# A change to a kernel

A Trainium2 kernel in raw Bass. Each change is traced through the code before it is run; then its result is given, and at the end why.

## The inputs

From the reference program:

~~~python
D_MODEL = 1024
BATCH = 1
SEQ = 1024
DEPTH = 1
DEC_BATCH = 1
DEC_SEQ = 256
PAST_LEN = 128
GRID_W = 64
BLOCK = 128
WINDOW = 128
ROPE_THETA = 10000.0
EPS = 1e-6
NEG_INF = -1e30
A_HEADS = 16
A_KV = 4
A_HD = 64
A_Q = A_HEADS * A_HD
A_KVW = A_KV * A_HD
B_HEADS = 8
B_KV = 2
B_HD = 128
B_Q = B_HEADS * B_HD
B_KVW = B_KV * B_HD
IN_COLS = A_Q + 2 * A_KVW + B_Q + 2 * B_KVW
IN_SPLITS = (A_Q, A_Q + A_KVW, A_Q + 2 * A_KVW, A_Q + 2 * A_KVW + B_Q, A_Q + 2 * A_KVW + B_Q + B_KVW)
N_BRANCH = 2
PK_HEADS = 8
N_KEYS = 128
N_EXPERTS = N_KEYS * N_KEYS
PK_DIM = 256
PK_HALF = PK_DIM // 2
PK_TOPK = 16
PEER_CHUNK = 128
kernel_name = 'hybrid_window_axial_peer_encoder'
_drawn_inputs = setup_inputs
def setup_inputs(seed: int = 0) -> dict:
    key = jax.random.key(seed)
    ks = jax.random.split(key, 20)
    f32 = jnp.float32
    D = D_MODEL
    def nrm(k, shape, scale):
        return jax.random.normal(k, shape, f32) * scale
    return {
        'x_prompt': nrm(ks[0], (BATCH, SEQ, D), 1.0),
        'x_sample': nrm(ks[1], (DEC_BATCH, DEC_SEQ, D), 1.0),
        'g_mix': 1.0 + nrm(ks[2], (DEPTH, D), 0.02),
        'w_in': nrm(ks[3], (DEPTH, D, IN_COLS), D ** -0.5),
        'w_gate': nrm(ks[4], (DEPTH, D, N_BRANCH * D), D ** -0.5),
        'b_gate': nrm(ks[5], (DEPTH, N_BRANCH * D), 0.02),
        'sink': nrm(ks[6], (DEPTH, A_HEADS), 0.5),
        'q_norm_g': 1.0 + nrm(ks[7], (DEPTH, B_HD), 0.02),
        'k_norm_g': 1.0 + nrm(ks[8], (DEPTH, B_HD), 0.02),
        'w_oa': nrm(ks[9], (DEPTH, A_Q, D), A_Q ** -0.5),
        'w_ob': nrm(ks[10], (DEPTH, B_Q, D), B_Q ** -0.5),
        'w_out': nrm(ks[11], (DEPTH, D, D), D ** -0.5),
        'g_ffn': 1.0 + nrm(ks[12], (DEPTH, D), 0.02),
        'w_query': nrm(ks[13], (DEPTH, D, PK_HEADS * PK_DIM), D ** -0.5),
        'sub_keys': nrm(ks[14], (DEPTH, PK_HEADS, 2, N_KEYS, PK_HALF), PK_HALF ** -0.5),
        'expert_u': nrm(ks[15], (DEPTH, N_EXPERTS, D), D ** -0.5),
        'expert_v': nrm(ks[16], (DEPTH, N_EXPERTS, D), PK_HEADS ** -0.5),
        'g_final': 1.0 + nrm(ks[17], (D,), 0.02),
    }
def setup_inputs(seed=0):
    import zlib
    import numpy as np
    out = dict(_drawn_inputs(seed))
    spreads = {}
    factors = {'g_mix': 4.646,
     'b_gate': 8.0,
     'sink': 8.0,
     'q_norm_g': 8.0,
     'k_norm_g': 8.0,
     'g_final': 8.251,
     'g_ffn': 8.0}
    for name, (base, spread) in spreads.items():
        noise = np.random.default_rng([zlib.crc32(name.encode()), seed]).standard_normal(out[name].shape)
        drawn = base * np.exp(spread * noise) if base else spread * noise
        out[name] = __import__('jax').numpy.asarray(drawn.astype(out[name].dtype))
    for name, factor in factors.items():
        out[name] = (out[name] * factor).astype(out[name].dtype)
    return out
~~~

## The kernel

This version passes the check below. Parts that the changes do not touch are left out, as marked.

~~~python
import concourse.bass as bass
from concourse import mybir
from contextlib import ExitStack
F32 = mybir.dt.float32
F32R = mybir.dt.float32r
BF16 = mybir.dt.bfloat16
I32 = mybir.dt.int32
U32 = mybir.dt.uint32
ALU = mybir.AluOpType
ACT = mybir.ActivationFunctionType
AXX = mybir.AxisListType.X
P = 128
D = 1024
KD = D // P
SAMPLE, PROMPT = 256, 1024
TOK = SAMPLE + PROMPT
NT = TOK // P
ST = SAMPLE // P
PT_ = PROMPT // P
AH, AKV, AD = 16, 4, 64
BH, BKV, BD = 8, 2, 128
A_SCALE = AD ** -0.5
B_SCALE = BD ** -0.5
QA, KA, VA, QB, KB, VB, GATE = 0, 1024, 1280, 1536, 2560, 2816, 3072
COLS = GATE + 2 * D
CW = 512
EPS = 1e-6
NEG = -1e30
ROPE_W = 2 * AD + 2 * BD
HEADS, KEYS, TOPK = 8, 128, 16
SLOTS = HEADS * TOPK
Q = 32
class Chain:
    def __init__(self, eng, sem):
        self.eng, self.sem = eng, sem
# ... lines 36 to 55 left out
    def sb(self, name, shape, dt=F32):
        return self.ctx.enter_context(self.nc.sbuf_tensor(f"{self.tag}_{name}", shape, dt))
    def ps(self, name, shape, dt=F32):
        return self.ctx.enter_context(self.nc.psum_tensor(f"{self.tag}_{name}", shape, dt))
    def sem(self, name):
        handle = self.nc.alloc_semaphore(name=f"{self.tag}_{name}")
        self.sems.append(handle)
        return handle
# ... lines 64 to 68 left out
NB_ = 10
CHUNKS = COLS // CW
ORDER = (2, 3, 4, 5, 0, 1, 6, 7, 8, 9)
CHUNKS_AHEAD = 3
class Hidden:
    def __init__(self, nc, m, kept, tile, experts, g_final, x2, out, ring):
        self.nc, self.experts, self.g_final, self.RING = nc, experts, g_final, ring
        rows = slice(tile * P, (tile + 1) * P)
# ... lines 77 to 90 left out
        for dst, src in zip((self.h, self.idx, self.g), self.kept):
# ... lines 92 to 153 left out
    def square_root(self, act):
        act.wait_ge(self.eps_set, 1)
        act.wait_ge(self.summed, 1)
        self.nc.scalar.activation(self.stat[:, 1:2], self.stat[:, 0:1], ACT.Sqrt, bias=self.eps[:],
                                  scale=1.0 / D).then_inc(self.root, 1)
class Plan:
    def __init__(self, first, count, places, group, lag):
        self.first, self.count, self.places, self.group, self.lag = first, count, places, group, lag
# ... lines 162 to 169 left out
    def at(self, place):
        lo, hi = place * self.total // self.places, (place + 1) * self.total // self.places
        return list(self.order())[lo:hi]
# ... lines 173 to 175 left out
    def added_by(self, place):
        done = list(self.order())[:(place + 1) * self.total // self.places]
# ... lines 178 to 189 left out
def phase_norm(nc, sems, tag, nt, x, g_mix, ident_d, ident, eps, const_ld, eps_set, hT, load_weights):
    with ExitStack() as ctx:
# ... lines 192 to 201 left out
        with nc.Block() as block:
            @block.sync
            def _(sp):
# ... lines 205 to 213 left out
            def _(act):
                act.wait_ge(eps_set, 1)
                def root(t):
                    act.wait_ge(sum_ready, t + 1)
                    nc.scalar.activation(rt[:, t % 2:t % 2 + 1], ss[:, t % 2:t % 2 + 1], ACT.Sqrt, bias=eps[:],
                                         scale=1.0 / D).then_inc(root_ready, 1)
# ... lines 220 to 227 left out
            def _(dve):
# ... lines 229 to 252 left out
            def _(pe):
# ... lines 254 to 261 left out
def phase_project(nc, sems, tag, nt, x, g_mix, w_all, ident_d, proj, rope, k_norm_g, state_d, given=None, bg=None):
    with ExitStack() as ctx:
        m = Mem(nc, ctx, sems, tag)
        NL, RB, SIDES = (CHUNKS_AHEAD, 1, 1) if bg else (6, 2, 2)
        hT, w = given or (m.sb("hT", [P, KD, nt * P]), m.sb("w", [P, NL, KD, CW]))
        THERE = NL if given else 0
        ident = m.sb("ident", [P, P])
        eps = m.sb("eps", [P, 1])
        const_ld, eps_set = m.sem("const_ld"), m.sem("eps_set")
        w_ld = [m.sem(f"w_ld{b}") for b in range(NL)]
        wv = w_all.rearrange("(k p) c -> p k c", p=P)
        def load_w(sp, c):
            at = ORDER[c] * CW
# ... lines 275 to 279 left out
        BQK = 1280
# ... lines 281 to 283 left out
        raw, tab = m.sb("raw", [P, RB, BQK + 256]), m.sb("tab", [P, RB, ROPE_W])
        ksq = m.sb("ksq", [P, BQK])
        kss, krt, rB = m.sb("kss", [P, NB_]), m.sb("krt", [P, NB_]), m.sb("rB", [P, nt, NB_])
# ... lines 287 to 294 left out
        kg_ld, pads_set, pads_stored = m.sem("kg_ld"), m.sem("pads_set"), m.sem("pads_stored")
# ... lines 296 to 299 left out
        kta_d, ktb_d, rb_d = state_d
# ... lines 301 to 307 left out
        with nc.Block() as block:
            @block.sync
            def _(sp):
# ... lines 311 to 318 left out
                for u in range(UNITS):
                    c, t = divmod(u, nt)
                    sp.wait_ge(staged[u % SIDES], u // SIDES + 1)
                    at = ORDER[c] * CW
# ... lines 323 to 329 left out
                    if (k := key_tile(u, -1)) is not None:
                        b, rows = k % RB, slice(k * P, (k + 1) * P)
# ... lines 332 to 360 left out
            def _(act):
                for u in range(UNITS):
# ... lines 363 to 373 left out
                    if (k := key_tile(u, 1)) is not None:
# ... lines 375 to 379 left out
                        nc.scalar.activation(krt[:], kss[:], ACT.Sqrt, bias=eps[:], scale=1.0 / BD).then_inc(krt_ready, 1)
# ... lines 381 to 389 left out
            def _(dve):
# ... lines 391 to 393 left out
                nc.vector.memset(kT[:, 0:KRA], 0.0).then_inc(pads_set, 1)
                for u in range(UNITS):
# ... lines 396 to 401 left out
                    if (k := key_tile(u, 1)) is not None:
# ... lines 403 to 406 left out
                        nc.vector.reduce_sum(kss[:], ksq[:].rearrange("p (h c) -> p h c", c=BD), AXX).then_inc(kss_ready, 1)
# ... lines 408 to 414 left out
                    if (k := key_tile(u, 2)) is not None:
                        b = k % RB
                        dve.wait_ge(krt_ready, k + 1)
                        nc.vector.reciprocal(rB[:, k, :], krt[:]).then_inc(rb_ready, 1)
# ... lines 419 to 421 left out
                        keys = raw[:, b, BH * BD:BQK].rearrange("p (h c) -> p h c", c=BD)
# ... lines 423 to 427 left out
                        rope_steps(nc.vector, link, kr[:, b, KRA:], kn[:], tmp[:],
                                   tab[:, b, 128:256], tab[:, b, 256:384], BKV, 2).then_inc(kr_ready, 1)
                        dve.wait_ge(kr_ready, k + 1)
            if bg:
                @block.gpsimd
                def _(pool):
                    bg.gather_upto(pool, SLOTS)
            @block.tensor
            def _(pe):
                for u in range(UNITS):
# ... lines 438 to 447 left out
                    if (n := key_tile(u, KEY_LAG)) is not None:
                        b = n % RB
                        if n == 0:
                            pe.wait_ge(const_ld, 32)
# ... lines 452 to 459 left out
def rope_steps(e, link, out, x, tmp, cos, sin, heads, sections):
    width = 64 * sections
    full = lambda ap: ap.rearrange("p (h c) -> p h c", c=width)
    e.tensor_tensor(full(out), full(x), cos.unsqueeze(1).to_broadcast([P, heads, width]), ALU.mult)
    for half in range(2):
        if sections == 1:
            cut = lambda ap, t: ap.rearrange("p (h t c) -> p h t c", t=2, c=32)[:, :, t, :]
            s = sin[:, half * 32:half * 32 + 32].unsqueeze(1).to_broadcast([P, heads, 32])
        else:
            cut = lambda ap, t: ap.rearrange("p (h s t c) -> p h s t c", s=sections, t=2, c=32)[:, :, :, t, :]
            s = sin.rearrange("p (s t c) -> p s t c", t=2, c=32)[:, :, half, :].unsqueeze(1).to_broadcast(
                [P, heads, sections, 32])
        last = e.tensor_tensor(cut(tmp, half), cut(x, 1 - half), s, ALU.mult)
    link(last)
    return e.tensor_tensor(out, out, tmp, ALU.add)
class Early:
    def __init__(self, nc, m, w):
        self.w0, self.ld, self.src = m.sb("w0", [P, KD, 512]), m.sem("ld"), w
    def load(self, sp):
        sp.dma_start(self.w0[:], self.src.rearrange("(k p) c -> p k c", p=P)[:, :, 0:512]).then_inc(self.ld, 16)
class Fills:
    def __init__(self, G, banks, hiding):
        self.number, self.engine, self.count = {}, [], []
        done = [0, 0]
        def add(name, side):
            self.number[name] = len(self.engine)
            done[side] += 1
            self.engine.append(side)
            self.count.append(done[side])
        for c in range(4):
            add(("q", 0, c), c % 2)
        for i in range(G):
# ... lines 492 to 510 stand in the diff
    def at(self, *name):
        return self.number[name]
    def side(self, *name):
        return self.engine[self.number[name]]
    def done(self, *name):
        return self.count[self.number[name]]
def phase_attend(nc, tag, nt, proj, rope, masks, sink, q_norm_g, ident_d, state_d, mixed, bg=None, slots=0, early=None):
    sems = []
    with ExitStack() as ctx:
        m = Mem(nc, ctx, sems, tag)
        G, KEYS_B = nt, nt * P
        BANKS = -(-nt // 4)
        SW = 3 * P + 1
# ... lines 524 to 542 stand in the diff
        t_full, t_free = m.sem("t_full"), [m.sem("t_free_act"), m.sem("t_free_dve")]
# ... lines 544 to 552 stand in the diff
            return (i + 1, 0) if i + 1 < G else None
        def hidden(i, n):
            return slots + PER * i + n
        def source(name):
            u = fills.at(*name)
            if name[0] == "q":
                return tb[:, u % 2, :].rearrange("p (h c) -> p h c", c=P)
            return tb[:, u % 2, 0:target(name).shape[-1]]
        def target(name):
            kind, i = name[0], name[1]
# ... lines 563 to 569 stand in the diff
        def empty(eng, copy, mine, name):
            if fills.side(*name) != mine:
                return
            kind, i = name[0], name[1]
            eng.wait_ge(t_full, fills.at(*name) + 1)
            if kind == "q" and i >= 2:
                eng.wait_ge(sa_full, BH * (i - 1))
                eng.wait_ge(sb_full, BH * (i - 1))
            if kind == "a" and BH * i + name[2] // 2:
                eng.wait_ge(values_a, BH * i + name[2] // 2)
            if kind == "b" and BH * i + name[2]:
                eng.wait_ge(values_b, BH * i + name[2])
            if kind == "o" and i:
                eng.wait_ge(ot_stored, 16 * i)
            copy(target(name), source(name)).then_inc(t_free[mine], 1)
        with nc.Block() as block:
            @block.sync
# ... lines 587 to 605 stand in the diff
                sp.wait_ge(q_ready, 1)
                sp.wait_ge(first_b_ready, 1)
                load(1)
                load_mask(1)
                for i in range(G):
                    if early and i == G - 4:
                        early.load(sp)
                    if i + 2 < G:
                        sp.wait_ge(q_ready, i + 2)
# ... lines 615 to 630 stand in the diff
                    if i:
                        pool.wait_ge(t_full, fills.at("q", i - 1, 3) + 1)
                    return rope_steps(nc.gpsimd, link, qr[:, 0:D], q[:, 0:D], qtmp[:], tab[:, b, 0:AD],
                                      tab[:, b, AD:2 * AD], AH, 1)
                def rope_b(i):
                    b = i % 2
                    three = lambda ap: ap.rearrange("p (h c) -> p h c", c=BD)
                    link(nc.gpsimd.tensor_tensor(three(qn[:]), three(q[:, D:]),
                                                 rB[:, i, 0:BH].unsqueeze(2).to_broadcast([P, BH, BD]), ALU.mult))
                    link(nc.gpsimd.tensor_tensor(three(qn[:]), three(qn[:]), qg[:].unsqueeze(1).to_broadcast([P, BH, BD]), ALU.mult))
                    rope_steps(nc.gpsimd, link, qr[:, D:], qn[:], qtmp[:], tab[:, b, 128:256], tab[:, b, 256:384],
                               BH, 2).then_inc(q_ready, 1)
# ... lines 643 to 649 stand in the diff
                    bg.gather_upto(pool, slots + bg.RING)
                for i in range(G):
                    if i + 1 < G:
                        link(rope_a(i + 1))
                        rope_b(i + 1)
                    if bg:
                        bg.gather_upto(pool, hidden(i, PER) + bg.RING)
            @block.scalar
            def _(act):
# ... lines 659 to 665 stand in the diff
                    act.wait_ge(nm_b, BH * i + g + 1)
                    nc.scalar.activation(prob_b[:], Sb[:, 0:KEYS_B], ACT.Exp, bias=nm[:, i % 2, h:h + 1], scale=B_SCALE,
                                         accum_out=rsum[:, i % 2, h:h + 1]).then_inc(prob_b_ready, 1)
                def move(*name):
                    empty(act, nc.scalar.copy, 0, name)
                for c in range(4):
                    move("q", 0, c)
                exp_a(0, 0)
                exp_b(0, 0)
                for i in range(G):
                    for g in range(BH):
# ... lines 677 to 682 stand in the diff
                            move("a", i, 2 * g + s)
                        if then and not bg:
                            exp_a(*then)
                        if then:
                            exp_b(*then)
                        for name in fills.others(i, g, G):
# ... lines 689 to 707 stand in the diff
                def max_b(i, g):
                    h = AH + g
# ... lines 710 to 727 stand in the diff
                    if not bg:
                        return
                    four, stage, n = place // 8 * 4, place // 4 % 2, place % 4
                    if stage == 0:
# ... lines 732 to 747 stand in the diff
                max_a(0, 0)
                max_b(0, 0)
                for i in range(G):
                    for g in range(BH):
                        then = after(i, g)
                        if then:
# ... lines 754 to 766 stand in the diff
                            move("a", i, 2 * g + s)
# ... lines 768 to 776 stand in the diff
                    u = fills.at(*name) - 2
                    if u >= 0:
                        pe.wait_ge(t_free[fills.engine[u]], fills.count[u])
                def moved(*name):
                    pe.wait_ge(t_free[fills.side(*name)], fills.done(*name))
                def turn(name, cells):
                    free(name)
                    bank = fills.at(*name) % 2
                    for t in range(cells.shape[-1] // P):
                        last = nc.tensor.transpose(tb[:, bank, t * P:(t + 1) * P], cells[:, t * P:(t + 1) * P], ident[:])
                    last.then_inc(t_full, 1)
                def queries(i, c):
                    if c == 0:
# ... lines 790 to 806 stand in the diff
                        moved("q", i, 2 + g // 4)
                    if BH * i + g:
                        pe.wait_ge(prob_b_ready, BH * i + g)
                    for c in range(0, KEYS_B, 512):
                        w = min(512, KEYS_B - c)
                        last = nc.tensor.matmul(Sb[:, c:c + w], qT[:, i % 2, 8 + g, :], kTB[:, g // 4, c:c + w],
                                                start=True, stop=True)
                    last.then_inc(sb_full, 1)
# ... lines 815 to 844 stand in the diff
                pe.wait_ge(state_ld, 32)
# ... lines 846 to 867 stand in the diff
    with ExitStack() as ctx:
        m = Mem(nc, ctx, sems, tag)
        ident = m.sb("ident", [P, P])
        early = early or Early(nc, m, w_oa)
# ... lines 872 to 874 left out
        bias = m.sb("bias", [P, 2 * D])
        mixT, gate, xt = m.sb("mixT", [P, 2, 2 * D]), m.sb("gate", [P, 2, 2 * D]), m.sb("xt", [P, D])
        part, merged, mT = m.sb("part", [P, 2, 512]), m.sb("merged", [P, D]), m.sb("mT", [P, D])
        Y, tb, Z = m.ps("Y", [P, 2, D]), m.ps("tb", [P, D]), m.ps("Z", [P, D])
# ... lines 879 to 885 left out
        plan = Plan(first, SLOTS - first, PLACES * G, 1, 1)
        def place(i, n):
            return n if i == 0 else 4 + PLACES * (i - 1) + n
        def turns(branch, transpose, project):
            branch(0, 0)
            branch(0, 1)
            for i in range(1, G + 1):
                if i < G:
                    branch(i, 0)
# ... lines 895 to 898 left out
        with nc.Block() as block:
            @block.sync
            def _(sp):
                def rows(i):
                    return slice(i * P, (i + 1) * P)
                def load_mix(i):
                    sp.dma_start(mixT[:, i % 2, :], mixed[rows(i), :]).then_inc(mix_ld[i % 2], 16)
                def load_gate(i):
                    sp.dma_start(gate[:, i % 2, :], proj[rows(i), GATE:]).then_inc(gate_ld[i % 2], 16)
                def load_x(i):
                    sp.dma_start(xt[:], x[rows(i), :]).then_inc(x_ld, 16)
# ... lines 910 to 912 left out
                for h in range(2):
                    for br, (dst, src) in enumerate(((wa, w_oa), (wb, w_ob))):
                        cols = slice(h * 512, h * 512 + 512)
                        if h + br:
                            sp.dma_start(dst[h][:], src.rearrange("(k p) c -> p k c", p=P)[:, :, cols]).then_inc(w_ld[h][br], 16)
                        if (h, br) == (0, 1):
                            load_gate(0)
                            sp.dma_start(bias[:], b_gate.broadcast_to([P, 2 * D])).then_inc(bias_ld, 16)
                sp.dma_start(ident[:], ident_d).then_inc(ident_ld, 16)
# ... lines 922 to 925 left out
                for i in range(G):
# ... lines 927 to 935 left out
                    sp.dma_start(x2[rows(i), :], xt[:]).then_inc(res_stored, 16)
# ... lines 937 to 943 left out
            def _(pool):
# ... lines 945 to 947 left out
                def add_bias(i):
                    pool.wait_ge(gate_ld[i % 2], 16 * (i // 2 + 1))
                    nc.gpsimd.tensor_tensor(gate[:, i % 2, :], gate[:, i % 2, :], bias[:], ALU.add).then_inc(biased, 1)
# ... lines 951 to 965 left out
            def _(act):
# ... lines 967 to 977 left out
                def spread(i):
                    act.wait_ge(m_transposed, i + 1)
                    nc.scalar.copy(mT[:], tb[:]).then_inc(mT_ready, 1)
# ... lines 981 to 985 left out
            def _(dve):
                def hide(i, n):
                    if bg:
                        plan.dve(bg, dve, place(i, n))
                def gates(i, h):
                    cols = slice(h * 512, h * 512 + 512)
# ... lines 992 to 1014 left out
            def _(pe):
                def branch(i, h):
# ... lines 1017 to 1028 left out
                def transpose(i):
                    if i == 0:
                        pe.wait_ge(ident_ld, 16)
                    pe.wait_ge(merged_ready, 2 * (i + 1))
                    if i:
                        pe.wait_ge(mT_ready, i)
                    for k in range(KD):
                        last = nc.tensor.transpose(tb[:, k * P:(k + 1) * P], merged[:, k * P:(k + 1) * P], ident[:])
                    last.then_inc(m_transposed, 1)
# ... lines 1038 to 1050 left out
def phase_query(nc, tag, x2, g_ffn, w_query, sub_keys, ident_d, iota_d, kept, x_next, g_mix, first_ds, hT_next, w_first):
    sems = []
    with ExitStack() as ctx:
        m = Mem(nc, ctx, sems, tag)
        B = ST
        assert B == 2 and PT_ == HEADS
        ident, iota, gffn, gmix = m.sb("ident", [P, P]), m.sb("iota", [P, TOPK]), m.sb("gffn", [P, D]), m.sb("gmix", [P, D])
        wq, keys = m.sb("wq", [P, 2, KD, 512]), m.sb("keys", [P, 2 * HEADS, KEYS])
# ... lines 1059 to 1062 left out
        qT = m.sb("qT", [P, 2, 2, B, P])
# ... lines 1064 to 1076 left out
        const_ld, gain_ld, mix_ld, ident_ld, eps_set = m.sem("const_ld"), m.sem("gain_ld"), m.sem("mix_ld"), m.sem("ident_ld"), m.sem("eps_set")
# ... lines 1078 to 1086 left out
        with nc.Block() as block:
            @block.sync
            def _(sp):
# ... lines 1090 to 1123 left out
            def _(pool):
                pool.wait_ge(mix_ld, 16)
                def scale(t):
                    x = xt[:, t % 2, :]
                    pool.wait_ge(scaled2, t + 1)
                    nc.gpsimd.tensor_scalar(x, x, stat2[:, 2, t:t + 1], None, ALU.mult).then_inc(normed2, 1)
                    pool.wait_ge(normed2, t + 1)
                    nc.gpsimd.tensor_tensor(x, x, gmix[:], ALU.mult).then_inc(ht_ready, 1)
# ... lines 1132 to 1134 left out
            def _(act):
# ... lines 1136 to 1175 left out
            def _(dve):
# ... lines 1177 to 1226 left out
                def invert(t):
                    dve.wait_ge(root2, t + 1)
                    nc.vector.reciprocal(stat2[:, 2, t:t + 1], stat2[:, 1, t:t + 1]).then_inc(scaled2, 1)
# ... lines 1230 to 1297 left out
GATHERED, DENSE = (0, 1, 2, 3, 4), (5, 6, 7)
NORM_ORDER = (0, 5, 6, 7, 1, 2, 3, 4)
# ... lines 1300 to 1305 left out
LEAD = 5
# ... lines 1307 to 1318 left out
        for _ in range(k):
# ... lines 1320 to 1352 left out
        on, first, every = self.on, DENSE[0], slice(0, HEADS)
# ... lines 1354 to 1379 left out
        done = 0
# ... lines 1381 to 1425 left out
        before, rest = self.e, len(GATHERED) * (STEPS + 1) - self.e
        cost = {"1": 5.2, "2": 3.5}
        whole = (EXPERT_CHUNKS - len(AHEAD)) * 4 * cost["1"] + EXPERT_CHUNKS * 6 * cost["2"]
        spent, last = 0.0, None
# ... lines 1430 to 1451 left out
def phase_mixed(nc, tag, x2, g_ffn, w_query, sub_keys, experts, u_turned, g_final, ident_d, iota_d, fold_d, unfold_d,
                scores_d, h_d, gates_d, acts_d, out):
    with ExitStack() as ctx:
# ... lines 1455 to 1458 left out
        NG, ND = len(GATHERED), len(DENSE)
        ident, iota = m.sb("ident", [P, P]), m.sb("iota", [P, P])
        gfin, keys, eps = m.sb("gfin", [P, D]), m.sb("keys", [P, 2 * HEADS, KEYS]), m.sb("eps", [P, 1])
# ... lines 1462 to 1482 left out
        qT = area[:, 12288:14336].rearrange("p (b v c) -> p b v c", b=2, v=2)
# ... lines 1484 to 1504 left out
        tb = acc[:, 0:2, :].rearrange("p a b -> p (a b)")
        wq_ld, xt_ld = [m.sem(f"wq_ld{b}") for b in range(2)], [m.sem(f"xt_ld{k}") for k in range(8)]
        scl_ld = [m.sem(f"scl_ld{b}") for b in range(SCL)]
        gffn_ld, ident_ld, const_ld, eps_set = (m.sem(n) for n in ("gffn_ld", "ident_ld", "const_ld", "eps_set"))
# ... lines 1509 to 1520 left out
        u_ld, v_ld, gc_ld = [m.sem(f"u_ld{b}") for b in range(3)], [m.sem(f"v_ld{b}") for b in range(2)], [m.sem(f"gc_ld{b}") for b in range(2)]
# ... lines 1522 to 1717 left out
                def turn(d):
                    act.wait_ge(ij_turned, d + 1)
                    if d >= 2:
                        act.wait_ge(gp_full, BLOCKS * (d - 1))
                        act.wait_ge(a_ready, BLOCKS * (d - 1))
                    nc.scalar.copy(ijgT[:, d % 2, :, :].rearrange("p a c -> p (a c)"), wk[:, 0, 0:3 * P]).then_inc(ij_spread, 1)
# ... lines 1724 to 1889 left out
                def turn(d):
                    dve.sem_inc(ij_ready, 1)
# ... lines 1892 to 1946 left out
                def add(c, g):
                    half, t = divmod(g, ND)
                    o, to = 6 * c + g, oacc[:, t, half * 512:half * 512 + 512]
                    dve.wait_ge(s2_full, o + 1)
                    if c == 0:
                        nc.vector.tensor_copy(to, wk[:, 2 + o % 2, :]).then_inc(added, 1)
                    else:
                        dve.wait_ge(added, o - 5)
                        nc.vector.tensor_tensor(to, to, wk[:, 2 + o % 2, :], ALU.add).then_inc(added, 1)
# ... lines 1956 to 2015 left out
                def turn(d):
                    nonlocal turned
                    turned = d + 1
                    pe.wait_ge(ij_ready, d + 1)
                    pe.wait_ge(q_ready, 32)
                    if units:
                        pe.wait_ge(ge_ready, units)
                    if d:
                        pe.wait_ge(ij_spread, d)
                    for a, x in enumerate((ij_of(d)[:, 0, :], ij_of(d)[:, 1, :], gd_of(d))):
                        last = nc.tensor.transpose(wk[:, 0, a * P:(a + 1) * P], x, ident[:])
                    last.then_inc(ij_turned, 1)
# ... lines 2028 to 2094 left out
        return nc.dram_tensor(name, shape, dt, kind="Internal").ap()
    proj, mixed, x2 = scratch("proj_dram", (TOK, COLS)), scratch("mixed_dram", (TOK, 2 * D)), scratch("x2_dram", (TOK, D))
    kept = [scratch("kept_h_dram", (TOK, D)), scratch("kept_idx_dram", (TOK, SLOTS), I32), scratch("kept_g_dram", (TOK, SLOTS))]
    def parts(prompt):
        rows = slice(SAMPLE, TOK) if prompt else slice(0, SAMPLE)
        tag, nt = ("prompt", PT_) if prompt else ("sample", ST)
# ... lines 2101 to 2104 left out
        tag, nt, state, (x_, proj_, mixed_, x2_, out_, rope_, masks_), kept_ = part
        phase_attend(nc, tag + "_att", nt, proj_, rope_, masks_, sink, q_norm_g, ident, state, mixed_, *hidden)
    def merge(part, *hidden):
        tag, nt, state, (x_, proj_, mixed_, x2_, out_, rope_, masks_), kept_ = part
        phase_merge(nc, tag + "_mrg", nt, x_, mixed_, proj_, b_gate, w_oa, w_ob, w_out, ident, x2_, *hidden)
    def project(part, given, bg):
        tag, nt, state, (x_, proj_, mixed_, x2_, out_, rope_, masks_), kept_ = part
# ... lines 2112 to 2115 left out
        tag, nt, state, (x_, proj_, mixed_, x2_, out_, rope_, masks_), kept_ = part
# ... lines 2117 to 2136 left out
        m = Mem(nc, normed, sems, "normed")
# ... lines 2138 to 2167 left out
        first, last = t in (0, ST), t in (ST - 1, NT - 1)
# ... lines 2169 to 2173 left out
    for half in range(2):
# ... lines 2175 to 2195 left out
    got = run_bass_kernel_spmd(nc, [ins], core_ids=[0]).results[0]["out_0_dram"]
    return got[SAMPLE:].reshape(1, PROMPT, D), got[:SAMPLE].reshape(1, SAMPLE, D)
~~~

## The check

Each version is built for the chip and then run in the instruction-level simulator with its race detector on. The run must end, and the outputs must be finite and agree with the reference within bounds. A version can fail by a data race, a semaphore race, a deadlock, NaN or inf, wrong values, a read of memory that it has not written, or a refusal by the build. The simulator fills memory that was never written with NaN and refuses most reads of bytes that still belong to an earlier tile.

## Change 1, to the kernel above

~~~diff
--- before.py
+++ after.py
@@ -492,19 +492,24 @@
             for g in range(BH):
                 for c in range(banks):
                     add(("b", i, g, c), c % 2)
+                for name in self.outputs(i, g):
+                    add(name, 0)
                 for s in range(2):
                     add(("a", i, 2 * g + s), 0 if hiding else s)
                 for n, name in enumerate(self.others(i, g, G)):
                     add(name, n % 2)
-        for n, c in enumerate((1, 3)):
-            add(("o", G - 1, c), n)
+        for name in self.outputs(G, 0):
+            add(name, 0)
         self.total = done
     @staticmethod
-    def others(i, g, G):
-        if g == 1 and i:
+    def outputs(i, g):
+        if g == 0 and i:
             return [("o", i - 1, 1), ("o", i - 1, 3)]
         if g == 4:
             return [("o", i, 0), ("o", i, 2)]
+        return []
+    @staticmethod
+    def others(i, g, G):
         if g in (5, 6) and i + 1 < G:
             return [("q", i + 1, 2 * (g - 5)), ("q", i + 1, 2 * (g - 5) + 1)]
         return []
@@ -524,19 +529,19 @@
         PER = 8
         fills = Fills(G, BANKS, bool(bg))
         ident, sinks, qg = m.sb("ident", [P, P]), m.sb("sinks", [P, AH]), m.sb("qg", [P, BD])
-        kTA, kTB = m.sb("kTA", [P, AKV, (G + 2) * P]), m.sb("kTB", [P, BKV, KEYS_B])
-        vA, vB = m.sb("vA", [P, G + 2, AKV * AD]), m.sb("vB", [P, nt, BKV * BD])
+        kTA, kTB = m.sb("kTA", [P, AKV, G * P]), m.sb("kTB", [P, BKV, KEYS_B])
+        vA, vB = m.sb("vA", [P, G, AKV * AD]), m.sb("vB", [P, nt, BKV * BD])
         rB = m.sb("rB", [P, nt, NB_])
         q, tab, mask = m.sb("q", [P, 2 * D]), m.sb("tab", [P, 2, ROPE_W]), m.sb("mask", [P, 2, 3 * P])
         qn, qtmp, qr = m.sb("qn", [P, D]), m.sb("qtmp", [P, D]), m.sb("qr", [P, 2 * D])
         qT = m.sb("qT", [P, 2, 16, P])
-        Sm, prob_a = m.sb("Sm", [P, 2, SW]), m.sb("prob_a", [P, 2, 2, SW])
+        Sm, prob_a = m.sb("Sm", [P, AH, SW]), m.sb("prob_a", [P, 2, 2, SW])
         prob_b = m.sb("prob_b", [P, KEYS_B])
         pT_a, pT_b = m.sb("pT_a", [P, 2, 3 * P]), m.sb("pT_b", [P, KEYS_B])
         mx, nm, rsum, rinv = (m.sb(n, [P, 2, AH + BH]) for n in ("mx", "nm", "rsum", "rinv"))
-        O, OT = m.sb("O", [P, 2 * D]), m.sb("OT", [P, 2 * D])
+        OT = m.sb("OT", [P, 2 * D])
         Sa, Sb, tb, Op = m.ps("Sa", [P, 2, 512]), m.ps("Sb", [P, 1024]), m.ps("tb", [P, 2, 512]), m.ps("Op", [P, 2, 512])
-        const_ld, state_ld, v_ld, pads_set = m.sem("const_ld"), m.sem("state_ld"), m.sem("v_ld"), m.sem("pads_set")
+        const_ld, norm_ld, state_ld, v_ld = m.sem("const_ld"), m.sem("norm_ld"), m.sem("state_ld"), m.sem("v_ld")
         q_ld = [m.sem(f"q_ld{b}") for b in range(2)]
         mask_ld = [m.sem(f"mask_ld{b}") for b in range(2)]
         q_ready, first_b_ready = m.sem("q_ready"), m.sem("first_b_ready")
@@ -544,9 +549,14 @@
         sa_full, sb_full = m.sem("sa_full"), m.sem("sb_full")
         nm_a, nm_b, prob_a_ready, prob_b_ready = m.sem("nm_a"), m.sem("nm_b"), m.sem("prob_a_ready"), m.sem("prob_b_ready")
         values_a, values_b = m.sem("values_a"), m.sem("values_b")
-        o_free, ot_stored = m.sem("o_free"), m.sem("ot_stored")
+        rinv_ready, o_free, ot_stored = m.sem("rinv_ready"), m.sem("o_free"), m.sem("ot_stored")
         pool_chain, chain = m.sem("pool_chain"), m.sem("chain")
         kta_d, ktb_d, rb_d = state_d
+        def near(i):
+            return max(i - 1, 0), min(i + 2, G)
+        def cells(i):
+            first, last = near(i)
+            return slice((3 - last + first) * P, 3 * P)
         def after(i, g):
             if g + 1 < BH:
                 return i, g + 1
@@ -563,7 +573,7 @@
             if kind == "q":
                 return qT[:, i % 2, 4 * name[2]:4 * name[2] + 4, :]
             if kind == "a":
-                return pT_a[:, name[2] % 2, :]
+                return pT_a[:, name[2] % 2, cells(i)]
             if kind == "b":
                 return pT_b[:, 512 * name[3]:512 * name[3] + min(512, KEYS_B - 512 * name[3])]
             return OT[:, 512 * name[2]:512 * name[2] + 512]
@@ -587,19 +597,20 @@
             def _(sp):
                 def load(i):
                     b, rows = i % 2, slice(i * P, (i + 1) * P)
+                    sp.dma_start(q[:, D:], proj[rows, QB:KB]).then_inc(q_ld[b], 16)
                     sp.dma_start(q[:, 0:D], proj[rows, QA:KA]).then_inc(q_ld[b], 16)
-                    sp.dma_start(q[:, D:], proj[rows, QB:KB]).then_inc(q_ld[b], 16)
                     sp.dma_start(tab[:, b, :], rope[rows, :]).then_inc(q_ld[b], 16)
                 def load_mask(i):
                     sp.dma_start(mask[:, i % 2, :], masks[i * P:(i + 1) * P, :]).then_inc(mask_ld[i % 2], 16)
+                for dst, src in ((rB[:], rb_d), (qg[:], q_norm_g.broadcast_to([P, BD]))):
+                    sp.dma_start(dst, src).then_inc(norm_ld, 16)
                 load(0)
                 load_mask(0)
-                for dst, src in ((rB[:], rb_d), (qg[:], q_norm_g.broadcast_to([P, BD])), (ident[:], ident_d),
-                                 (sinks[:], sink.broadcast_to([P, AH]))):
+                for dst, src in ((ident[:], ident_d), (sinks[:], sink.broadcast_to([P, AH]))):
                     sp.dma_start(dst, src).then_inc(const_ld, 16)
-                sp.dma_start(kTA[:], kta_d).then_inc(state_ld, 16)
+                sp.dma_start(kTA[:], kta_d[:, :, P:(G + 1) * P]).then_inc(state_ld, 16)
                 sp.dma_start(kTB[:], ktb_d).then_inc(state_ld, 16)
-                sp.dma_start(vA[:, 1:nt + 1, :], proj[:, VA:QB].rearrange("(t p) c -> p t c", p=P)).then_inc(v_ld, 16)
+                sp.dma_start(vA[:], proj[:, VA:QB].rearrange("(t p) c -> p t c", p=P)).then_inc(v_ld, 16)
                 sp.dma_start(vB[:], proj[:, VB:GATE].rearrange("(t p) c -> p t c", p=P)).then_inc(v_ld, 16)
                 if bg:
                     bg.load(sp)
@@ -615,16 +626,12 @@
                         load(i + 2)
                         sp.wait_ge(nm_a, AH * (i + 1))
                         load_mask(i + 2)
-                    for name in (("o", i, 1), ("o", i, 3)):
-                        sp.wait_ge(t_free[fills.side(*name)], fills.done(*name))
+                    sp.wait_ge(o_free, 4 * (i + 1))
                     sp.dma_start(mixed[i * P:(i + 1) * P, :], OT[:]).then_inc(ot_stored, 16)
                 sp.wait_ge(ot_stored, 16 * G)
             @block.gpsimd
             def _(pool):
                 link = Chain(pool, pool_chain)
-                nc.gpsimd.memset(vA[:, 0, :], 0.0)
-                nc.gpsimd.memset(vA[:, G + 1, :], 0.0)
-                pool.sem_inc(pads_set, 1)
                 def rope_a(i):
                     b = i % 2
                     pool.wait_ge(q_ld[b], 48 * (i // 2 + 1))
@@ -643,7 +650,7 @@
                     pool.wait_ge(q_ready, i + 1)
                 rope_a(0).then_inc(q_ready, 1)
                 pool.wait_ge(q_ready, 1)
-                pool.wait_ge(const_ld, 64)
+                pool.wait_ge(norm_ld, 32)
                 if bg:
                     pool.wait_ge(state_ld, 32)
                     pool.wait_ge(v_ld, 32)
@@ -659,7 +666,8 @@
                 def exp_a(i, g):
                     for h in (2 * g, 2 * g + 1):
                         act.wait_ge(nm_a, AH * i + h + 1)
-                        nc.scalar.activation(prob_a[:, g % 2, h % 2, :], Sm[:, h % 2, :], ACT.Exp, bias=nm[:, i % 2, h:h + 1],
+                        keys = slice(cells(i).start, SW)
+                        nc.scalar.activation(prob_a[:, g % 2, h % 2, keys], Sm[:, h, keys], ACT.Exp, bias=nm[:, i % 2, h:h + 1],
                                              accum_out=rsum[:, i % 2, h:h + 1]).then_inc(prob_a_ready, 1)
                 def exp_b(i, g):
                     h = AH + g
@@ -677,6 +685,8 @@
                         then = after(i, g)
                         for c in range(BANKS):
                             move("b", i, g, c)
+                        for name in fills.outputs(i, g):
+                            move(*name)
                         if then and bg:
                             exp_a(*then)
                         for s in range(2):
@@ -689,19 +699,20 @@
                             move(*name)
                         if bg and g in (1, 5):
                             bg.gelu(act, hidden(i, g - 1), 4)
-                for c in (1, 3):
-                    move("o", G - 1, c)
+                for name in fills.outputs(G, 0):
+                    move(*name)
             @block.vector
             def _(dve):
                 link = Chain(dve, chain)
                 def max_a(i, g):
                     dve.wait_ge(sa_full, BH * i + g + 1)
-                    if BH * i + g:
-                        dve.wait_ge(prob_a_ready, AH * i + 2 * g)
+                    if i:
+                        dve.wait_ge(prob_a_ready, AH * (i - 1) + 2 * g + 2)
+                    skip = (near(i)[0] - i + 1) * P
                     for h in (2 * g, 2 * g + 1):
-                        nc.vector.tensor_copy(Sm[:, h % 2, SW - 1:SW], sinks[:, h:h + 1])
                         link(nc.vector.tensor_tensor_reduce(
-                            out=Sm[:, h % 2, 0:SW - 1], in0=Sa[:, h % 2, 0:SW - 1], in1=mask[:, i % 2, :], scale=A_SCALE,
+                            out=Sm[:, h, cells(i)], in0=Sa[:, h % 2, cells(i)],
+                            in1=mask[:, i % 2, skip:skip + 3 * P - cells(i).start], scale=A_SCALE,
                             scalar=NEG, op0=ALU.add, op1=ALU.max, accum_out=mx[:, i % 2, h:h + 1]))
                         nc.vector.tensor_scalar(nm[:, i % 2, h:h + 1], mx[:, i % 2, h:h + 1], sinks[:, h:h + 1], -1.0,
                                                 ALU.max, ALU.mult).then_inc(nm_a, 1)
@@ -710,18 +721,18 @@
                     dve.wait_ge(sb_full, BH * i + g + 1)
                     link(nc.vector.reduce_max(mx[:, i % 2, h:h + 1], Sb[:, 0:KEYS_B], AXX))
                     nc.vector.tensor_scalar(nm[:, i % 2, h:h + 1], mx[:, i % 2, h:h + 1], -B_SCALE, None, ALU.mult).then_inc(nm_b, 1)
-                def divide(i, half):
-                    for c, hs, full in ((half, slice(8 * half, 8 * half + 8), values_a),
-                                        (2 + half, slice(AH + 4 * half, AH + 4 * half + 4), values_b)):
-                        n = hs.stop - hs.start
+                def invert(i, half):
+                    heads = slice(8 * half, 8 * half + 8), slice(AH + 4 * half, AH + 4 * half + 4)
+                    dve.wait_ge(prob_a_ready, AH * i + 8 * half + 8)
+                    dve.wait_ge(prob_b_ready, BH * i + 4 * half + 4)
+                    for hs in heads:
+                        nc.vector.reciprocal(rinv[:, i % 2, hs], rsum[:, i % 2, hs]).then_inc(rinv_ready, 1)
+                def scale(i, half):
+                    for c, full in ((half, values_a), (2 + half, values_b)):
+                        name = "o", i, c
                         dve.wait_ge(full, BH * i + 4 * half + 4)
-                        if i:
-                            dve.wait_ge(t_full, fills.at("o", i - 1, c) + 1)
-                        link(nc.vector.reciprocal(rinv[:, i % 2, hs], rsum[:, i % 2, hs]))
-                        nc.vector.tensor_tensor(O[:, 512 * c:512 * c + 512].rearrange("p (h c) -> p h c", h=n),
-                                                Op[:, c // 2, :].rearrange("p (h c) -> p h c", h=n),
-                                                rinv[:, i % 2, hs].unsqueeze(2).to_broadcast([P, n, 512 // n]),
-                                                ALU.mult).then_inc(o_free, 1)
+                        dve.wait_ge(t_free[0], fills.done(*name))
+                        nc.vector.tensor_tensor(target(name), Op[:, c // 2, :], target(name), ALU.mult).then_inc(o_free, 1)
                 def move(*name):
                     empty(dve, nc.vector.tensor_copy, 1, name)
                 def hide(i, place):
@@ -732,16 +743,18 @@
                         bg.dot_of(dve, hidden(i, four + n))
                     else:
                         bg.add_of(dve, hidden(i, four + n), 4)
-                dve.wait_ge(const_ld, 64)
+                dve.wait_ge(norm_ld, 32)
                 dve.wait_ge(q_ld[0], 48)
                 three = lambda ap: ap.rearrange("p (h c) -> p h c", c=BD)
-                normed = O[:, 0:D]
+                normed = OT[:, 0:D]
                 link(nc.vector.tensor_tensor(three(normed), three(q[:, D:]),
                                              rB[:, 0, 0:BH].unsqueeze(2).to_broadcast([P, BH, BD]), ALU.mult))
                 link(nc.vector.tensor_tensor(three(normed), three(normed), qg[:].unsqueeze(1).to_broadcast([P, BH, BD]), ALU.mult))
-                rope_steps(nc.vector, link, qr[:, D:], normed, O[:, D:2 * D], tab[:, 0, 128:256], tab[:, 0, 256:384],
+                rope_steps(nc.vector, link, qr[:, D:], normed, OT[:, D:2 * D], tab[:, 0, 128:256], tab[:, 0, 256:384],
                            BH, 2).then_inc(first_b_ready, 1)
                 dve.wait_ge(first_b_ready, 1)
+                dve.wait_ge(const_ld, 32)
+                nc.vector.tensor_copy(Sm[:, :, SW - 1:SW], sinks[:].unsqueeze(2))
                 for c in range(4):
                     move("q", 0, c)
                 dve.wait_ge(mask_ld[0], 16)
@@ -754,13 +767,17 @@
                             if then[1] == 0:
                                 dve.wait_ge(mask_ld[then[0] % 2], 16 * (then[0] // 2 + 1))
                             max_a(*then)
+                        if g == 4:
+                            invert(i, 0)
+                        if g == 0 and i:
+                            invert(i - 1, 1)
                         for c in range(BANKS):
                             move("b", i, g, c)
+                        hide(i, 2 * g)
                         if g == 4:
-                            divide(i, 0)
+                            scale(i, 0)
                         if g == 0 and i:
-                            divide(i - 1, 1)
-                        hide(i, 2 * g)
+                            scale(i - 1, 1)
                         if then:
                             max_b(*then)
                         for s in range(2):
@@ -768,9 +785,8 @@
                         hide(i, 2 * g + 1)
                         for name in fills.others(i, g, G):
                             move(*name)
-                divide(G - 1, 1)
-                for c in (1, 3):
-                    move("o", G - 1, c)
+                invert(G - 1, 1)
+                scale(G - 1, 1)
             @block.tensor
             def _(pe):
                 def free(name):
@@ -790,17 +806,29 @@
                         pe.wait_ge(q_ready, i + 1)
                     turn(("q", i, c), qr[:, 512 * c:512 * c + 512])
                 def results(i, c):
-                    pe.wait_ge(o_free, 4 * i + 2 * (c % 2) + c // 2 + 1)
-                    turn(("o", i, c), O[:, 512 * c:512 * c + 512])
+                    half, name = c % 2, ("o", i, c)
+                    pe.wait_ge(rinv_ready, 4 * i + 2 * half + c // 2 + 1)
+                    free(name)
+                    bank = fills.at(*name) % 2
+                    for t in range(4):
+                        if c // 2 == 0:
+                            h = 8 * half + 2 * t
+                            rows = rinv[:, i % 2, h:h + 2].unsqueeze(2).to_broadcast([P, 2, AD])
+                        else:
+                            h = AH + 4 * half + t
+                            rows = rinv[:, i % 2, h:h + 1].to_broadcast([P, BD])
+                        last = nc.tensor.transpose(tb[:, bank, t * P:(t + 1) * P], rows, ident[:])
+                    last.then_inc(t_full, 1)
                 def scores_a(i, g):
                     if g % 4 == 0:
                         moved("q", i, g // 4)
                     if BH * i + g:
                         pe.wait_ge(nm_a, AH * i + 2 * g)
+                    first, end = near(i)
                     for s in range(2):
                         rows = slice(s * AD, s * AD + AD)
-                        last = nc.tensor.matmul(Sa[:, s, 0:3 * P], qT[rows, i % 2, g, :],
-                                                kTA[rows, g // 2, i * P:(i + 3) * P], start=True, stop=True)
+                        last = nc.tensor.matmul(Sa[:, s, cells(i)], qT[rows, i % 2, g, :],
+                                                kTA[rows, g // 2, first * P:end * P], start=True, stop=True)
                     last.then_inc(sa_full, 1)
                 def scores_b(i, g):
                     if g % 4 == 0:
@@ -815,30 +843,36 @@
                 def spread_a(i, g):
                     for s in range(2):
                         pe.wait_ge(prob_a_ready, AH * i + 2 * g + s + 1)
-                        turn(("a", i, 2 * g + s), prob_a[:, g % 2, s, 0:3 * P])
+                        turn(("a", i, 2 * g + s), prob_a[:, g % 2, s, cells(i)])
                 def spread_b(i, g):
                     pe.wait_ge(prob_b_ready, BH * i + g + 1)
                     for c in range(BANKS):
                         turn(("b", i, g, c), prob_b[:, 512 * c:512 * c + min(512, KEYS_B - 512 * c)])
+                def emptied(i, g, branch):
+                    if g % 4 == 0 and BH * i + g:
+                        pe.wait_ge(o_free, 4 * i + 2 * (g // 4) + branch - 1)
                 def values_of_a(i, g):
+                    first, end = near(i)
+                    at = cells(i).start
                     for h in (2 * g, 2 * g + 1):
                         moved("a", i, h)
-                        if h % 8 == 0 and BH * i + g:
-                            pe.wait_ge(o_free, 4 * i + 2 * (h // 8) - 1)
-                        for t in range(3):
-                            last = nc.tensor.matmul(Op[:, 0, h % 8 * AD:h % 8 * AD + AD], pT_a[:, h % 2, t * P:(t + 1) * P],
-                                                    vA[:, i + t, h // 4 * AD:h // 4 * AD + AD], start=(t == 0), stop=(t == 2))
+                    emptied(i, g, 0)
+                    for t in range(first, end):
+                        for s in range(2):
+                            last = nc.tensor.matmul(Op[s * AD:s * AD + AD, 0, g % 4 * P:g % 4 * P + P],
+                                                    vA[:, t, g // 2 * AD:g // 2 * AD + AD],
+                                                    pT_a[:, s, at + (t - first) * P:at + (t - first + 1) * P],
+                                                    start=(t == first), stop=(t == end - 1))
                     last.then_inc(values_a, 1)
                 def values_of_b(i, g):
                     for c in range(BANKS):
                         moved("b", i, g, c)
-                    if g % 4 == 0 and BH * i + g:
-                        pe.wait_ge(o_free, 4 * i + 2 * (g // 4))
+                    emptied(i, g, 1)
                     for t in range(nt):
-                        last = nc.tensor.matmul(Op[:, 1, g % 4 * BD:g % 4 * BD + BD], pT_b[:, t * P:(t + 1) * P],
-                                                vB[:, t, g // 4 * BD:g // 4 * BD + BD], start=(t == 0), stop=(t == nt - 1))
+                        last = nc.tensor.matmul(Op[:, 1, g % 4 * P:g % 4 * P + P], vB[:, t, g // 4 * BD:g // 4 * BD + BD],
+                                                pT_b[:, t * P:(t + 1) * P], start=(t == 0), stop=(t == nt - 1))
                     last.then_inc(values_b, 1)
-                pe.wait_ge(const_ld, 64)
+                pe.wait_ge(const_ld, 32)
                 pe.wait_ge(first_b_ready, 1)
                 for c in range(4):
                     queries(0, c)
@@ -846,22 +880,23 @@
                 scores_a(0, 0)
                 scores_b(0, 0)
                 pe.wait_ge(v_ld, 32)
-                pe.wait_ge(pads_set, 1)
                 for i in range(G):
                     for g in range(BH):
                         then = after(i, g)
                         if then:
                             scores_a(*then)
                         spread_b(i, g)
+                        for _, j, c in fills.outputs(i, g):
+                            results(j, c)
                         if then:
                             scores_b(*then)
                         spread_a(i, g)
                         values_of_b(i, g)
                         values_of_a(i, g)
-                        for kind, j, c in fills.others(i, g, G):
-                            (queries if kind == "q" else results)(j, c)
-                for c in (1, 3):
-                    results(G - 1, c)
+                        for _, j, c in fills.others(i, g, G):
+                            queries(j, c)
+                for _, j, c in fills.outputs(G, 0):
+                    results(j, c)
     release(nc, sems)
 def phase_merge(nc, tag, G, x, mixed, proj, b_gate, w_oa, w_ob, w_out, ident_d, x2, bg=None, first=0, early=None):
     sems = []
~~~

### Trace

1. Diff, in order.
- `Fills`: new `outputs(i, g)`, all on side 0; `others` keeps only "q".
- Memory: `kTA`, `vA` lose two pad blocks; `Sm` becomes `[P, AH, SW]`; `O` goes.
- Semaphores: `norm_ld`, `rinv_ready` added; `pads_set` removed.
- `near`/`cells`: 2 or 3 key blocks; `target("a")` sliced.
- Sync: `rB`, `qg` on `norm_ld`; `const_ld` totals 32; kTA's source cut; store waits `o_free`.
- Pool: pad memsets removed, wait on `norm_ld`.
- Scalar: `exp_a` uses `Sm[:, h, keys]`; `outputs` moved after "b".
- Vector: `max_a` cut, `divide` split into `invert` and `scale`; sinks copied once; `OT` is scratch for the first rope.
- Tensor: `results` transposes broadcast `rinv`; value matmuls give transposed output; `emptied`.

2. Is fill order the same everywhere? `Fills` adds, per (i,g): b, outputs, a, others. PE issues `spread_b`, `results`, `spread_a`, then `queries`. ACT moves b, outputs, a, others. DVE moves b, a, others; outputs have side 0, so it needs none. At the end all use `outputs(G, 0)`, giving o(G-1,1), o(G-1,3). `free` waits on fill u-2, the same `tb` bank. The numbering agrees.

3. Are the key windows right? For G=8, i=0: `near`=(0,2), `cells`=128:384. i=3: (2,5), 0:384. i=7: (6,8), 128:384. Mask `skip` is (0-0+1)*128=128 at i=0, taking mask 128:384, blocks "self, next". At i=7 skip is 0, length 256, blocks "previous, self". For G=2 both trips use kTA blocks 0:2. kTA loads `kta_d[:, :, P:(G+1)*P]`, so block t is tile t, as with vA. Sa writes 256 columns from 128, within one bank. The left cells of Sm and prob_a at i=0 are never written; are they read? `keys = slice(cells(i).start, SW)` and `prob_a[..., cells(i)]` skip them. `turn` transposes 2 blocks into `tb[..., 0:256]`; `source` reads `target(name).shape[-1]`=256; pT_a 128:384 is then read from `at`=128. Every read has a writer.

4. Sm and the sink column. `tensor_copy(Sm[:, :, SW-1:SW], sinks[:].unsqueeze(2))` has [P,16,1] on both sides, after `dve.wait_ge(const_ld, 32)`. Does ACT see it? ACT waits `nm_a`, incremented by later DVE instructions, after `link` has waited on the first reduce; VectorE is a strict FIFO by the Trainium skill's TensorE page. Later reduces write only up to column 384 exclusive, so the sink stays. Reuse of slot h at trip i: `prob_a_ready >= AH*(i-1)+2g+2`; at i=1,g=0 it is 2, exactly heads 0 and 1 of trip 0. The old g-1 wait is not needed with 16 slots. prob_a itself: `exp_a(i,g+1)` on ACT follows an ACT move of a(g-1), whose `t_full` covers the transposes of g-1. Closed.

5. Moved constants. rB and qg are read by Pool and DVE after `norm_ld` 32 (two DMAs). ident and sinks are covered by `const_ld` 32 on PE and DVE. Waiting for the complete total is sound. The removed `pads_set` wait guarded pad blocks that no longer exist; v_ld 32 covers vA. Both halves of q share `q_ld`, awaited at 48, so the swap is harmless.

6. `OT` as scratch. The first rope reads and writes OT, then increments `first_b_ready`; PE waits for it before any transpose, and ACT's first copy into OT waits on `t_full` for o(0,0). Closed.

7. invert/results/scale counts. `invert(i,0)` needs prob_a 16i+8 and prob_b 8i+4: heads 0..7 and B heads 0..3, hence the rsum columns it reads. It increments `rinv_ready` to 4i+1, 4i+2; half 1 to 4i+3, 4i+4. PE waits 4i+2*half+c//2+1: c=0→1, 2→2, 1→3, 3→4 at i=0. Match. rinv slot i%2 is rewritten at i+2, long after `scale(i,1)` waited on `t_free[0]` for copies that follow those transposes.
rsum slot reuse: exp_a(i+2,0) needs max_a(i+2,0), issued on DVE at (i+1,7), after invert(i,1) at (i+1,0).

8. Layout and PSUM groups. The A matmul has lhsT vA [128,64], rhs pT_a [128,128], output `Op[s*64:s*64+64, 0, 128*(g%4)...]`: row s*64+d, column token, head 2g+s. The old transpose of O put that head pair in the same rows and column block of OT. The broadcast `rinv[h:h+2]` transposes to rows s*64+d with head h+s, h=8*half+2t, t=g%4. B gives head 4*half+t. All agree.
Interleaved s=0 and s=1 groups share a bank. Does `start=True` for s=1 clear s=0? The Trainium skill's PSUM page gives the zero region as bank by written quadrants; s=0 covers quadrants 0-1, s=1 covers 2-3. They are independent. Successive g use disjoint columns after the previous group has ended.

9. Legality. `scale` reads one PSUM input (Op) and one SBUF input, in-place on the second with equal patterns. The output at partition 64 is a legal column tile. The `[P,2,64]` step-0 operand of `transpose` is new: every earlier operand was 2-D. Data elements number 128 per partition, and the step pattern stays in the row. Whether the builder's transpose takes a 3-D shape is shown nowhere; the Trainium skill does not say. It remains a risk, not a finding.

10. Is there a cycle at (i,4)? PE: scores_a(5), spread_b(4), results(i,0) waiting rinv. DVE: max_a(i,5) needs that scores_a; invert needs exps 0..3, already issued by ACT at g=2; then move b, hide, scale. PE's second result needs the bank of the last b fill, which ACT or DVE empties before `scale`. ACT moves o after b, waiting `ot_stored` 16i; that store waits `o_free` 4i, reached at DVE (i,0). Then scale runs, raising o_free to 4i+2; PE's `emptied(i,4,1)` wants 4i+2 and branch 0 wants 4i+1. At (1,0): wants 4 and 3, from `scale(0,1)`, which waits values 8 from trip 0. No cycle. After the last trip, results are fed by invert(G-1,1) and consumed by scale.

11. Output store. `o_free >= 4*(i+1)` follows all four products of trip i. The next copies into OT wait 16 times their trip on `ot_stored`, so DMA read and rewrite are ordered. Op reads by DVE precede PE rewrites through `emptied`; tb rewrites through `free`.

12. Space per partition changes by Sm +21560, kTA -4096, vA -2048, O -8192: +7224 bytes. Without the background pass, prompt totals about 140 KiB, far under 208 KiB. With it, `Hidden` buffers and the ring size are left out, so that total cannot be formed.

13. No ordering, index or numerical fault was found. The riskiest new access is the in-place `scale` over OT, closed by `dve.wait_ge(t_free[0], fills.done(*name))` and the store's `o_free` wait. What remains is a build refusal from the 3-D broadcast transpose or the unseen space. The forecast is a pass.

Verdict before the run: it passes the check (chance of passing: 76 in 100).

### Result

The version was refused by the build.

~~~text
AssertionError: matmul: the stationary operand (lhsT) lowers to [[48, 128], [1, 2], [0, 64]], which must be a [K, M] pattern with exactly one free dimension (got 3 dims including the partition dim); slice or rearrange lhsT so its free dims merge (the compiler back end: "RHS AP can only have one free dimension")
  line 2141, in attend: phase_attend(nc, tag + "_att", nt, proj_, rope_, masks_, sink, q_norm_g, ident, state, mixed_, *hidden)
  line 790, in phase_attend: @block.tensor
  line 890, in _: results(j, c)
  line 820, in results: last = nc.tensor.transpose(tb[:, bank, t * P:(t + 1) * P], rows, ident[:])
~~~

## Trying a fix

Step 9 of the trace met this operand and left it as a build risk. The transpose lowers `rows` as the stationary operand, so `[1, 2], [0, 64]` is the head pair and its broadcast over AD. Two free dims with steps 1 and 0 cannot merge. The repair needs one head per transpose, each written to its own 64 partitions of `tb`.

~~~diff
--- before.py
+++ after.py
@@ -811,12 +811,11 @@
                     free(name)
                     bank = fills.at(*name) % 2
+                    base, width = (8 * half, AD) if c // 2 == 0 else (AH + 4 * half, BD)
+                    per = P // width
                     for t in range(4):
-                        if c // 2 == 0:
-                            h = 8 * half + 2 * t
-                            rows = rinv[:, i % 2, h:h + 2].unsqueeze(2).to_broadcast([P, 2, AD])
-                        else:
-                            h = AH + 4 * half + t
-                            rows = rinv[:, i % 2, h:h + 1].to_broadcast([P, BD])
-                        last = nc.tensor.transpose(tb[:, bank, t * P:(t + 1) * P], rows, ident[:])
+                        for s in range(per):
+                            h = base + per * t + s
+                            last = nc.tensor.transpose(tb[s * width:(s + 1) * width, bank, t * P:(t + 1) * P],
+                                                       rinv[:, i % 2, h:h + 1].to_broadcast([P, width]), ident[:])
                     last.then_inc(t_full, 1)
                 def scores_a(i, g):
~~~

Each stationary operand now has one free dim of step 0, 64 or 128 long. Head h+s fills rows s*64 to s*64+63, the layout of `Op`, and the last transpose still makes the one `t_full` increment, so no count moves. New is a transpose written at partition 64, a column tile that `values_of_a` also uses. Refusal of the step-0 operand, the `Hidden` space total and faults hidden behind the build error remain the risks. Chance of passing: 77 in 100.

The patched version was refused by the build.

~~~text
DOES NOT COMPILE: (Matmult: I-1295)Source Kernel "kernel:"File "kernel.py",line 818 [INTERNAL_ERROR] [NCC_IBIR151] PSUM partition on transpose matrix multiplication outputs must be 0, got partition 64 instead!
[cut]
~~~

### A second try, on top of the first

The first cause held but its patch fell short: the three-dimensional operand is gone, and the patched call breaks another rule. NCC_IBIR151 on line 818 wants partition 0 for the output of a transpose and got 64. In `results`, `c // 2 == 0` gives width AD = 64, so s=1 writes `tb[64:128, ...]`. The B branch has width 128 and starts at 0. The message names transpose outputs; the rest of its stack is cut. The rows must still land at 64 to match `Op`, so the fill must be an ordinary matmul. With `ident` moving, lhsT.T @ rhs gives row r, token n the value rinv[n, h], which is what the transpose gave. Other printed transposes (`turn` in `phase_attend`, `phase_mixed`, `phase_merge`) write all partitions from 0.

~~~diff
--- before.py
+++ after.py
@@ -816,6 +816,7 @@
                         for s in range(per):
                             h = base + per * t + s
-                            last = nc.tensor.transpose(tb[s * width:(s + 1) * width, bank, t * P:(t + 1) * P],
-                                                       rinv[:, i % 2, h:h + 1].to_broadcast([P, width]), ident[:])
+                            last = nc.tensor.matmul(tb[s * width:(s + 1) * width, bank, t * P:(t + 1) * P],
+                                                    rinv[:, i % 2, h:h + 1].to_broadcast([P, width]), ident[:],
+                                                    start=True, stop=True)
                     last.then_inc(t_full, 1)
                 def scores_a(i, g):
~~~

A matmul with 64 output rows at partition 64 is the shape `values_of_a` issues. Each product is one reciprocal times 1 plus zeros, so values stay within bounds, and `start=True` makes every group stand alone in its columns of `tb`. The operands, waits and `t_full` count are unchanged. The same column tile in `values_of_a`, the step-0 operand and any fault later than this build stage remain the risks. Chance of passing: 83 in 100.

The patched version passed the check.

The run confirms that one-head stationary operands and matmuls at partition 64 build and give right values; it was not run on a chip. The patch cures the fault. It gives up the transpose in the B branch as well, whose operand and partition 0 start broke neither stated rule. "the fill must be an ordinary matmul" is too strong: a transpose of a pair first copied to [P, 128] would start at partition 0. No other printed place needs mending.

## Why change 1 failed

The first message states the deciding rule: the stationary operand is a [K, M] pattern with one free dimension. Before the change `results` passed `O[:, 512 * c:512 * c + 512]` to `turn`, which cuts plain 128-column slices and fills all partitions of `tb`. That kept both this rule and the one the first patch met, that a transpose's output starts at partition 0. An ordinary matmul may start at 64.

On a chip. The build refuses this version, so no program exists and nothing reaches a chip.

The trace in hindsight. Step 9 reached the right operand and called it "a risk, not a finding", and step 13 still forecast a pass.

The test was available. The Trainium skill's TensorE page gives a transpose as a matmul, `out = in.T @ identity`, so `rows` takes the place of lhsT. Writing out its steps and counts sets it apart: every other printed stationary operand is a plain slice or one broadcast column. Step 9's remark that the step pattern stays in the row answers a different rule, that on partitions.

Step 9 also calls an output at partition 64 a legal column tile. In change 1 that output is a matmul's, in `values_of_a`, and the last run bears it out. It was the first try that carried it over to a transpose, where it does not hold.

Step 4 closes `prob_a` too quickly. Without the background pass ACT moves only the first of each pair of "a" fills, so its move of a(g-1) does not cover the second transpose of g-1. The reuse is safe there because `exp_a(*then)` also follows ACT's move of a(g), whose `t_full` count comes after both.

Step 12's difference of +7224 bytes is right. Its 140 KiB total is not derived there.

To carry over. When a change feeds a broadcast view to a TensorE transpose or matmul as the stationary operand, write out its step and count pairs and check that the free dimensions merge into one; two values each repeated at step 0 do not. If a float32 fill like this one is then split by partitions, use an ordinary float32 matmul for any part that starts above partition 0, since, as the message puts it, a transpose's output must be at partition 0.
